# A change to a kernel

A Trainium2 kernel in Tile. Each change is traced through the code before it is run; then its result is given, and at the end why.

## The inputs

From the reference program:

~~~python
D_MODEL = 2048
BATCH = 1
SEQ = 256
DEPTH = 1
S5_WIDTH = D_MODEL // 2
S5_GROUP = 16
S5_GROUPS = S5_WIDTH // S5_GROUP
S5_STATE = 64
S5_DT_MIN = 0.001
S5_DT_MAX = 0.1
DN_HEADS = 8
DN_DK = 128
DN_DV = 128
DN_QK_WIDTH = DN_HEADS * DN_DK
DN_V_WIDTH = DN_HEADS * DN_DV
DN_CONV = 4
DN_CHUNK = 64
DN_DT_MIN = 0.001
DN_DT_MAX = 0.1
FFN_DIM = 5632
FFN_CONV = 3
NORM_EPS = 1e-6
OFF_U = S5_WIDTH
OFF_QKV = OFF_U + 2 * DN_QK_WIDTH + DN_V_WIDTH
OFF_Z = OFF_QKV + DN_V_WIDTH
OFF_BETA = OFF_Z + DN_HEADS
OFF_ALPHA = OFF_BETA + DN_HEADS
OFF_GS = OFF_ALPHA + D_MODEL
N_IN = OFF_GS + D_MODEL
SPLITS = [OFF_U, OFF_QKV, OFF_Z, OFF_BETA, OFF_ALPHA, OFF_GS]
kernel_name = "hybrid_s5_gdn_convffn"
~~~

The reference program's inputs, by name, type and shape:

~~~text
x: float32 [1, 256, 2048]
mix_norm_w: float32 [1, 2048]
w_in: float32 [1, 2048, 9232]
s5_log_dt: float32 [1, 64]
s5_a_re: float32 [1, 64, 64]
s5_a_im: float32 [1, 64, 64]
s5_b_re: float32 [1, 64, 64, 16]
s5_b_im: float32 [1, 64, 64, 16]
s5_c_re: float32 [1, 64, 16, 64]
s5_c_im: float32 [1, 64, 16, 64]
s5_d: float32 [1, 1024]
s5_glu_w: float32 [1, 1024, 4096]
dn_conv_w: float32 [1, 4, 3072]
dn_a_log: float32 [1, 8]
dn_dt_bias: float32 [1, 8]
dn_norm_w: float32 [1, 128]
dn_proj_w: float32 [1, 1024, 2048]
w_out: float32 [1, 2048, 2048]
ffn_norm_w: float32 [1, 2048]
ffn_up: float32 [1, 2048, 11264]
ffn_conv_w: float32 [1, 3, 11264]
ffn_down: float32 [1, 5632, 2048]
final_norm_w: float32 [2048]
~~~

## The kernel

This version passes the check below. Parts that the changes do not touch are left out, as marked.

~~~python
import math
from contextlib import ExitStack
import numpy as np
import concourse.bass as bass
import concourse.tile as tile
from concourse import mybir
from concourse._compat import with_exitstack
F32 = mybir.dt.float32
F32R = mybir.dt.float32r
AF = mybir.ActivationFunctionType
ALU = mybir.AluOpType
AX = mybir.AxisListType
PSUM = bass.MemoryType.PSUM
T = 256
D = 2048
KD = D // 128
S5W = 1024
NCT = S5W // 128
NQ = 32
M2 = T // 2
H = 8
# ... lines 22 to 24 left out
EPS = 1e-6
MAGIC = 1.5 * 2.0 ** 23
TWO_PI = 2.0 * math.pi
C1 = 6.28125
C2 = 1015.0 / 524288.0
C3 = float(np.float32(TWO_PI - C1 - C2))
PI_IN = 3.1415925
TURN = 6.2831850
RATES = (1.5, 1.0, 2.0)
_C = {}
def _consts():
    cols = []
    off = 0
    def add(name, a):
        nonlocal off
        _C[name] = (off, off + a.shape[1])
        off += a.shape[1]
        cols.append(a.astype(np.float32))
    p = np.arange(128)
    r = p % 64
# ... lines 45 to 53 stand in the diff
    add("i2", (r[:, None] == c[None, :]))
    add("neg", np.where(c[None, :] >= r[:, None], 0.0, -1e30))
    add("m1", ((r[:, None] % 2 == 0) & (c[None, :] == r[:, None] + 1)))
    for b in (2, 4, 8, 16, 32):
        rb, cb = r[:, None] // b, c[None, :] // b
        add(f"m{b}", (rb % 2 == 1) & (cb == rb - 1))
    second = off
    add("tri", (p[:, None] <= p[None, :]) & same)
    add("suf", (p[:, None] > p[None, :]) & same)
    add("par0", np.repeat((par == 0)[:, None], 128, 1))
    add("par1", np.repeat((par == 1)[:, None], 128, 1))
# ... lines 65 to 77 stand in the diff
    w_in, glu_w, dn_proj_w, w_out = w_in[0], s5_glu_w[0], dn_proj_w[0], w_out[0]
    ffn_up, ffn_down = ffn_up[0], ffn_down[0]
    base = ctx.enter_context(tc.tile_pool(name="base", bufs=1))
    wp = ctx.enter_context(tc.tile_pool(name="wp", bufs=2))
    ev = ctx.enter_context(tc.tile_pool(name="ev", bufs=2))
    pmm = ctx.enter_context(tc.tile_pool(name="pmm", bufs=4, space=PSUM))
    paux = ctx.enter_context(tc.tile_pool(name="paux", bufs=4, space=PSUM))
    def aux():
        return paux.tile([128, 512], F32, tag="aux", name="aux")
    recent = {}
    extra = []
    turn = [0]
    def load_split(w, kc, kk, c0, ncol):
        turn[0] += 1
        wr = wp.tile([128, kk, ncol], F32, tag="wr", name="wr", bufs=3)
# ... lines 93 to 95 left out
        with tc.high_priority(offset=3000):
            SP.dma_start(wr, w[kc * 128:(kc + kk) * 128, c0:c0 + ncol].rearrange("(k p) c -> p k c", p=128))
        with tc.high_priority(offset=2000):
            A.copy(wh, wr)
            recent["split"] = V.tensor_tensor(wl, wr, f32(wh), op=ALU.subtract)
        return wh, wl
    def stream(w, kt, c0, ncol, acts, on_tile, first_ct=None, halves=True):
        nt = ncol // 128
        ct0 = c0 // 128 if first_ct is None else first_ct
        kk = min(kt, 1024 // ncol)
        ps = [pmm.tile([128, 512], F32, tag="mm", name="mm") for _ in range(nt)]
        for kc in range(0, kt, kk):
            wh, wl = load_split(w, kc, kk, c0, ncol)
            for k in range(kk):
                kg = kc + k
                first, last = kg == 0, kg == kt - 1
                for j in range(nt):
                    cs = slice(j * 128, (j + 1) * 128)
                    if halves:
                        PE.matmul(ps[j], wh[:, k, cs], acts[:, kg, :], start=first, stop=False)
                    else:
                        PE.matmul(ps[j][:, :T], wh[:, k, cs], acts[:, kg, :T], start=first, stop=False)
                        PE.matmul(ps[j][:, :T], wh[:, k, cs], acts[:, kg, T:], start=False, stop=False)
                    PE.matmul(ps[j][:, :T], wl[:, k, cs], acts[:, kg, :T], start=False, stop=last)
            yield
        for j in range(nt):
            on_tile(ct0 + j, ps[j])
    def stream_tok(w, kt, c0, acts, on_block, col0=None, tail=0):
        ps = [pmm.tile([128, 512], F32, tag="mm", name="mm") for _ in range(2)]
        def mms(kc, wt, h):
            wh, wl = wt
            for k in range(2):
# ... lines 128 to 130 left out
                PE.matmul(ps[h], hi, wh[:, k, :], start=(kg == 0), stop=False)
                PE.matmul(ps[h], hi, wl[:, k, :], start=False, stop=False)
                PE.matmul(ps[h], lo, wh[:, k, :], start=False, stop=(kg == kt - 1))
        c = c0 if col0 is None else col0
        late = []
        for kc in range(0, kt, 2):
            wt = load_split(w, kc, 2, c0, 512)
# ... lines 138 to 147 left out
    def evac(ps, dst):
        tmp = ev.tile([128, T], F32, tag="evt", name="evt")
        A.copy(tmp, ps[:, T:])
        V.tensor_tensor(dst, ps[:, :T], tmp, op=ALU.add)
    def split(src, hi, lo):
        A.copy(hi, src)
        V.tensor_tensor(lo, src, f32(hi), op=ALU.subtract)
    def chain(*gens):
        for g in gens:
            yield from g
    def blocks(w, kt, c0, c1, acts, on_tile, first_ct=None, halves=True):
        for c in range(c0, c1, 256):
            yield from stream(w, kt, c, 256, acts, on_tile,
                              None if first_ct is None else first_ct + (c - c0) // 128, halves)
    def blocks_tok(w, kt, c0, c1, acts, on_block):
        for c in range(c0, c1, 512):
            yield from stream_tok(w, kt, c, acts, on_block, c - c0)
    def drive(main, aux_gen=None, rate=1.0):
        acc = 0.0
        for _ in main:
            if aux_gen is not None:
                acc += rate
                while acc >= 1.0:
                    acc -= 1.0
                    next(aux_gen, None)
# ... lines 173 to 194 stand in the diff
    ident = C("ident")
    V.memset(half_pi, math.pi / 2)
    V.memset(mh, -0.5)
    p2stack = ExitStack()
    p2 = p2stack.enter_context(tc.tile_pool(name="p2", bufs=1))
    kq = p2.tile([128, 2, 4, 4, 2, 64], F32, name="kq")
    vv = p2.tile([128, 4, 4, 2, 64], F32, name="vv")
    zt = p2.tile([128, 4, 4, 2, 64], F32, name="zt")
    ustack = ExitStack()
# ... lines 204 to 279 stand in the diff
    lo_t = s5.tile([128, NQ, 16], F32, name="lo_t")
    hi_t = s5.tile([128, NQ, 8], F32, name="hi_t")
# ... lines 282 to 293 stand in the diff
        V.scalar_tensor_tensor(hl, n0, -C1, th, op0=ALU.mult, op1=ALU.add)
        V.scalar_tensor_tensor(hl, n0, -C2, hl, op0=ALU.mult, op1=ALU.add)
        V.tensor_scalar(ll, n0, -C3, None, op0=ALU.mult)
        yield
        hk, nk, lk, ang = (sl(256).rearrange("p (j q) -> p j q", j=8) for _ in range(4))
        for j in range(8):
            V.tensor_scalar(hk[:, j], hl, float(2 ** j), None, op0=ALU.mult)
            V.tensor_scalar(lk[:, j], ll, float(2 ** j), None, op0=ALU.mult)
        yield
        V.tensor_scalar(nk, hk, 1.0 / TWO_PI, MAGIC, op0=ALU.mult, op1=ALU.add)
        V.tensor_scalar(nk, nk, MAGIC, None, op0=ALU.subtract)
        V.scalar_tensor_tensor(hk, nk, -C1, hk, op0=ALU.mult, op1=ALU.add)
# ... lines 306 to 308 left out
        V.tensor_tensor(ang, hk, lk, op=ALU.add)
        V.tensor_scalar(ang, ang, PI_IN, -PI_IN, op0=ALU.min, op1=ALU.max)
        yield
        ab, sn, cs, sh = (sl(32) for _ in range(4))
        V.scalar_tensor_tensor(ab, ang[:, 0], -1.0, ang[:, 0], op0=ALU.mult, op1=ALU.max)
        A.activation(sn, ang[:, 0], AF.Sin)
        A.activation(cs, ab, AF.Sin, bias=half_pi, scale=-1.0)
        A.activation(sh, ang[:, 0], AF.Sin, scale=0.5)
        tn = nk
        V.tensor_scalar(tn, ang, 1.0 / TWO_PI, None, op0=ALU.mult)
        for tab, j0, nb in ((lo_t, 1, 4), (hi_t, 5, 3)):
            V.memset(tab[:, :, 0:1], 0.0)
            for k in range(nb):
                n = 2 ** k
                V.tensor_tensor(tab[:, :, n:2 * n], tab[:, :, :n], tn[:, j0 + k, :, None].to_broadcast([128, NQ, n]), op=ALU.add)
            wrap = sl(NQ * 2 ** nb).rearrange("p (q n) -> p q n", q=NQ)
            V.tensor_scalar(wrap, tab, MAGIC, None, op0=ALU.add)
            V.tensor_scalar(wrap, wrap, MAGIC, None, op0=ALU.subtract)
            V.tensor_tensor(tab, tab, wrap, op=ALU.subtract)
# ... lines 328 to 330 left out
        with tc.issue_after(recent["split"].ins):
            V.tensor_tensor(ar, mag, cs, op=ALU.mult)
        V.tensor_tensor(ai, mag, sn, op=ALU.mult)
        V.tensor_tensor(m2, mag, mag, op=ALU.mult)
        nr, t0, den = sl(32), sl(32), sl(32)
        V.tensor_tensor(t0, sh, sh, op=ALU.mult)
        V.scalar_tensor_tensor(t0, t0, 2.0, mag, op0=ALU.mult, op1=ALU.mult)
        V.scalar_tensor_tensor(nr, mag, -1.0, t0, op0=ALU.add, op1=ALU.subtract)
        V.tensor_tensor(den, lr, lr, op=ALU.mult)
        V.tensor_tensor(t0, li, li, op=ALU.mult)
        V.tensor_tensor(den, den, t0, op=ALU.add)
        V.reciprocal(den, den)
        yield
        V.tensor_tensor(cr, nr, lr, op=ALU.mult)
        V.tensor_tensor(t0, ai, li, op=ALU.mult)
        V.tensor_tensor(cr, cr, t0, op=ALU.add)
        V.tensor_tensor(cr, cr, den, op=ALU.mult)
        V.tensor_tensor(ci, ai, lr, op=ALU.mult)
        V.tensor_tensor(t0, nr, li, op=ALU.mult)
        V.tensor_tensor(ci, ci, t0, op=ALU.subtract)
        V.tensor_tensor(ci, ci, den, op=ALU.mult)
        yield
        t1 = s5.tile([128, NQ, 16], F32, tag="tmp", name="t1", bufs=2)
        t2 = s5.tile([128, NQ, 16], F32, tag="tmp", name="t2", bufs=2)
        def cmul(o, i, f_re, f_im):
            fr = f_re[:, :, None].to_broadcast([128, NQ, 16])
            fi = f_im[:, :, None].to_broadcast([128, NQ, 16])
            V.tensor_tensor(t1, i[0], fr, op=ALU.mult)
            V.tensor_tensor(t2, i[1], fi, op=ALU.mult)
            V.tensor_tensor(o[0], t1, t2, op=ALU.subtract)
# ... lines 361 to 365 left out
        bni = [bn[:, i] for i in range(2)]
        bbi = [sl(512).rearrange("p (q h) -> p q h", q=NQ) for _ in range(2)]
        yield from cmul(bbi, bni, cr, ci)
        yield from cmul(bni, bbi, ar, ai)
        bm = p1.tile([128, 2, NQ, 2, 2, 16], F32, tag="g16a", name="bm")
        with tc.issue_after(mag_pow.ins):
            G.memset(bm, 0.0)
        for i in range(2):
            for e, src in enumerate((bni[i], bbi[i])):
                for r in range(2):
                    A.copy(bm[64 * r:64 * r + 64, i, :, e, r, :], src[64 * r:64 * r + 64])
        yield
        for c in range(NCT):
            ps = aux()
            for s in range(2):
                for i in range(2):
                    o = 256 * s + 128 * i
                    PE.transpose(ps[:, o:o + 128], bm[:, i, 4 * c + 2 * s:4 * c + 2 * s + 2].rearrange("p q e r h -> p (q e r h)"), ident)
# ... lines 384 to 403 stand in the diff
            t1 = s5.tile([128, 16, 32], F32, tag="tmp", name="t1", bufs=2)
            t2 = s5.tile([128, 16, 32], F32, tag="tmp", name="t2", bufs=2)
            fr = ar[:, q, None].to_broadcast([128, 16, 32])
            fi = ai[:, q, None].to_broadcast([128, 16, 32])
            V.tensor_tensor(t1, cv[0][:, q], fr, op=ALU.mult)
            V.tensor_tensor(t2, cv[1][:, q], fi, op=ALU.mult)
            V.tensor_tensor(cv[2][:, q], t1, t2, op=ALU.add)
            yield
            V.tensor_tensor(t1, cv[1][:, q], fr, op=ALU.mult)
            V.tensor_tensor(t2, cv[0][:, q], fi, op=ALU.mult)
            V.tensor_tensor(cv[3][:, q], t1, t2, op=ALU.subtract)
            yield
        G.memset(ht, 0.0)
        ps = aux()
        for c in range(NCT):
            for pr in range(4):
                q = 4 * c + pr
                for i in range(2):
                    PE.matmul(ps[32 * pr:32 * pr + 32, 32 * c:32 * c + 32],
                              bm[:, i, q, 1].rearrange("p r h -> p (r h)"), cv[i][:, q],
                              start=(i == 0), stop=(i == 1), tile_position=(0, 32 * pr))
        for pr in range(4):
            A.copy(ht[32 * pr:32 * pr + 32, :, 32 * pr:32 * pr + 32],
                   ps[32 * pr:32 * pr + 32, :256].rearrange("p (c s) -> p c s", c=NCT))
        yield
    def s5_tile(c):
        scr = s5.tile([128, 4, 1024], F32, tag="scr", name="scr")
        av, bv, zv, wv = (scr[:, i, :].rearrange("p (q i m) -> p q i m", q=4, i=2) for i in range(4))
        tab = s5.tile([128, 2, 4, M2], F32, tag="tab", name="tab")
        tn = s5.tile([128, 4, 8, 16], F32, tag="tmp", name="tn", bufs=2)
        rn = s5.tile([128, 4, 8, 16], F32, tag="tmp", name="rn", bufs=2)
        q4 = slice(4 * c, 4 * c + 4)
        V.tensor_tensor(tn, hi_t[:, q4, :, None].to_broadcast([128, 4, 8, 16]),
                        lo_t[:, q4, None, :].to_broadcast([128, 4, 8, 16]), op=ALU.add)
        V.tensor_scalar(rn, tn, MAGIC, None, op0=ALU.add)
        V.scalar_tensor_tensor(tn, rn, MAGIC, tn, op0=ALU.subtract, op1=ALU.subtract)
        V.scalar_tensor_tensor(rn, tn, -1.0, tn, op0=ALU.mult, op1=ALU.max)
        A.activation(tab[:, 0].rearrange("p q m -> p (q m)"), rn.rearrange("p q a b -> p (q a b)"), AF.Sin,
                     bias=half_pi, scale=-TURN)
        A.activation(tab[:, 1].rearrange("p q m -> p (q m)"), tn.rearrange("p q a b -> p (q a b)"), AF.Sin, scale=-TURN)
        yield
        for pr in range(4):
            ps = aux()
            s, b = pr // 2, pr % 2
            rows = slice(64 * b, 64 * b + 64)
            for i in range(2):
                PE.matmul(ps[:, 128 * i:128 * i + 128], bx[rows, c, s, i, :], us[rows, c, s, :], start=True, stop=True)
            pv = ps[:, :256].rearrange("p (i m) -> p i m", i=2)
            V.tensor_tensor(av[:, pr], pv, tab[:, 0, pr, None, :].to_broadcast([128, 2, M2]), op=ALU.mult)
            V.tensor_tensor(bv[:, pr], pv, tab[:, 1, pr, None, :].to_broadcast([128, 2, M2]), op=ALU.mult)
            yield
        V.tensor_tensor(zv[:, :, 0], av[:, :, 0], bv[:, :, 1], op=ALU.add)
        V.tensor_tensor(zv[:, :, 1], av[:, :, 1], bv[:, :, 0], op=ALU.subtract)
        yield
        for pr in range(4):
            m2 = col[:, 2, 4 * c + pr:4 * c + pr + 1].to_broadcast([128, M2])
# ... lines 460 to 463 left out
        X = s5.tile([128, 2, 4, M2 + 1], F32, tag="X", name="X")
        G.memset(X[:, :, :, 0:1], 0.0)
        V.tensor_tensor(av, wv, tab[:, 0, :, None, :].to_broadcast([128, 4, 2, M2]), op=ALU.mult)
        yield
        V.tensor_tensor(bv, wv, tab[:, 1, :, None, :].to_broadcast([128, 4, 2, M2]), op=ALU.mult)
        yield
        V.tensor_tensor(X[:, 0, :, 1:], av[:, :, 0], bv[:, :, 1], op=ALU.subtract)
        V.tensor_tensor(X[:, 1, :, 1:], bv[:, :, 0], av[:, :, 1], op=ALU.add)
        yield
        ps = aux()
        for e in range(2):
            for pr in range(4):
                for i in range(2):
                    PE.matmul(ps[32 * pr:32 * pr + 32, M2 * e:M2 * (e + 1)],
                              ct_[:, (2 if e == 0 else 0) + i, c, 32 * pr:32 * pr + 32], X[:, i, pr, e:e + M2],
                              start=(i == 0), stop=(e == 1 and i == 1), skip_group_check=True,
                              tile_position=(0, 32 * pr))
            if e == 0:
                PE.matmul(ps[:, :M2], ht[:, c, :], u[:, c, 0, :], start=False, stop=True, skip_group_check=True)
        uc = u[:, c].rearrange("p e m -> p (e m)")
        V.scalar_tensor_tensor(uc, uc, cd[:, c:c + 1], ps[:, :T], op0=ALU.mult, op1=ALU.add)
        yield
    def s5_all():
        yield from s5_prep()
# ... lines 488 to 494 stand in the diff
                for b in range(2):
                    for e in range(2):
                        pr = 2 * s + b
                        G.dma_start(us[64 * b + 32 * e:64 * b + 32 * e + 32, cs, s, :], u[32 * pr:32 * pr + 32, cs, e, :])
    def chunked(t, hd):
        return t[:, :, hd % 4, hd // 4, :]
    def by_chunk(ap):
        return ap.rearrange("p (n s) -> p n s", n=4)
    def on_qkv(ct, ps):
# ... lines 504 to 524 stand in the diff
    s5stack.close()
    rstack = ExitStack()
    rp_ = rstack.enter_context(tc.tile_pool(name="rp", bufs=1, side="right"))
    ys5 = rp_.tile([128, NCT, 2 * T], F32R, name="ys5")
    ydn = rp_.tile([128, H, 2 * T], F32R, name="ydn")
    g2 = rp_.tile([128, 2, D], F32, name="g2")
    with tc.issue_after(recent["sig"].ins):
        for c in range(NCT):
            y = ev.tile([128, T], F32, tag="cacc", name="yg")
            last = A.activation(y.rearrange("p (m e) -> p m e", e=2), u[:, c].rearrange("p e m -> p m e"), AF.Gelu)
            split(y, ys5[:, c, :T], ys5[:, c, T:])
    ustack.close()
    dn = p2stack.enter_context(tc.tile_pool(name="dn", bufs=1))
    gt = dn.tile([128, 16], F32, name="gt")
    bt = dn.tile([128, 16], F32, name="bt")
    eg = dn.tile([128, 4, 16], F32, name="eg")
    neg_eg = dn.tile([128, 16], F32, name="neg_eg")
    dtab = dn.tile([128, 16, 64], F32, name="dtab")
    st = dn.tile([128, 2, 4, 128], F32, name="st")
    cst2 = dn.tile([128, NCONST_B - NCONST_A], F32, name="cst2")
    sums = dn.tile([128, 4, 128], F32, tag="vn", name="sums")
    same = dn.tile([128, 128], F32, tag="sq", name="same", bufs=2)
    vec = dn.tile([128, 2, H], F32, name="vec")
    SP.dma_start(cst2, consts[:, NCONST_A:NCONST_B])
    SP.dma_start(sums.rearrange("p i n -> p (i n)"), consts[:, NCONST_B:NCONST_B + 512])
    SP.dma_start(same, consts[:, NCONST_B + 512:])
    SP.dma_start(vec[:, 0], dn_a_log[0:1].to_broadcast([128, H]))
    SP.dma_start(vec[:, 1], dn_dt_bias[0:1].to_broadcast([128, H]))
    def K(name):
        a, b = _C[name]
        return cst2[:, a - NCONST_A:b - NCONST_A]
    def stream_ba():
        ps = pmm.tile([128, 512], F32, tag="mm", name="mm")
        for kc in range(0, KD, 8):
            wr = wp.tile([128, 8, 16], F32, tag="wr", name="wr", bufs=3)
            SP.dma_start(wr, w_in[kc * 128:(kc + 8) * 128, 5120:5136].rearrange("(k p) c -> p k c", p=128))
            wb = wp.tile([128, 8, 128], F32R, tag="wh", name="wb")
            G.memset(f32(wb[:, :, 32:]), 0.0)
            split(wr, wb[:, :, :16], wb[:, :, 16:32])
            for k in range(8):
                PE.matmul(ps, wb[:, k, :], hbuf[:, kc + k, :], start=(kc + k == 0), stop=(kc + k == KD - 1))
            yield
        with tc.issue_after(last.ins):
            decays(ps)
    def decays(ps):
# ... lines 570 to 575 stand in the diff
        for n in range(4):
# ... lines 577 to 583 stand in the diff
        V.tensor_tensor(xa, pv[:, :, 1, :], vec[:, 1:2].to_broadcast([128, 4, H]), op=ALU.add)
        V.tensor_scalar(m, xa, 0.0, None, op0=ALU.max)
        V.scalar_tensor_tensor(ab, xa, -1.0, xa, op0=ALU.mult, op1=ALU.max)
        A.activation(e, ab, AF.Exp, scale=-1.0)
        V.tensor_scalar(t, e, 2.0, None, op0=ALU.add)
        V.reciprocal(t, t)
        V.tensor_tensor(s, e, t, op=ALU.mult)
        V.tensor_tensor(s2, s, s, op=ALU.mult)
        V.tensor_scalar(p, s2, 1.0 / 17.0, None, op0=ALU.mult)
        for n in (15, 13, 11, 9, 7, 5, 3):
            V.scalar_tensor_tensor(p, p, 1.0 / n, s2, op0=ALU.add, op1=ALU.mult)
        V.scalar_tensor_tensor(p, p, 1.0, s, op0=ALU.add, op1=ALU.mult)
        V.scalar_tensor_tensor(m, p, 2.0, m, op0=ALU.mult, op1=ALU.add)
        g4, b4 = (a.rearrange("p (n h) -> p n h", n=4) for a in (gt, bt))
        for g in range(2):
            r, hs = slice(64 * g, 64 * g + 64), slice(4 * g, 4 * g + 4)
            V.reciprocal(b4[r], b[r, :, hs])
            V.scalar_tensor_tensor(g4[r], m[r, :, hs], -1.0, na[r, :, hs].to_broadcast([64, 4, 4]), op0=ALU.mult, op1=ALU.mult)
        pc = aux()
        for i in range(4):
            PE.matmul(pc[:, 16 * i:16 * (i + 1)], sums[:, i, :], gt, start=True, stop=True)
        gc = dn.tile([128, 16], F32, name="gc")
# ... lines 606 to 608 left out
        for q in range(2):
            gb = gc[:, 8 * q:8 * q + 8, None].to_broadcast([128, 8, 64])
            dg = dn.tile([128, 8, 64], F32, tag="vs", name="dg", bufs=2)
            V.tensor_tensor(dg, K("i2")[:, None, :].to_broadcast([128, 8, 64]), gb, op=ALU.mult)
            pd = aux()
            PE.matmul(pd, same, dg.rearrange("p h c -> p (h c)"), start=True, stop=True)
            t = dn.tile([128, 8, 64], F32, tag="o", name="t", bufs=2)
            V.tensor_tensor(t, pd.rearrange("p (h c) -> p h c", h=8), gb, op=ALU.subtract)
            V.tensor_tensor(t, t, K("neg")[:, None, :].to_broadcast([128, 8, 64]), op=ALU.add)
# ... lines 618 to 620 left out
    def bc4(ap, n):
        return ap[:, :, None].to_broadcast([ap.shape[0], 4, n])
# ... lines 623 to 625 left out
    def dn_pre(n):
        i4 = slice(4 * n, 4 * n + 4)
        sm = dn.tile([128, 6, 8], F32, tag="sm", name="sm", bufs=4)
        ssq, rp, brk, f_ = (sm[:, i] for i in range(4))
        ke = dn.tile([128, 4, 128], F32, tag="ke", name="ke", bufs=3)
        for i in range(2):
            ps = aux()
            for h in range(4):
                PE.transpose(ps[:, 128 * h:128 * (h + 1)], kq[:, i, n, h].rearrange("p g s -> p (g s)"), ident)
            sq = dn.tile([128, 128], F32, tag="sq", name="sq", bufs=2)
            for h in range(4):
                A.activation(sq, ps[:, 128 * h:128 * (h + 1)], AF.Square, accum_out=ssq[:, 4 * i + h:4 * i + h + 1])
            if i == 0:
                for h in range(4):
                    A.activation(ke[:, h], ps[:, 128 * h:128 * (h + 1)], AF.Copy, scale=eg[:, 1, 4 * n + h:4 * n + h + 1])
            yield
        V.tensor_scalar(ssq, ssq, EPS, None, op0=ALU.add)
        G.tensor_tensor(rp, ssq, K("pw"), op=ALU.pow)
# ... lines 644 to 646 left out
        ps = aux()
        for h in range(4):
            for g in range(2):
                PE.matmul(ps[64 * g:64 * g + 64, 128 * h:128 * (h + 1)], kq[:, 0, n, h, g], kq[:, :, n, h, g],
                          start=True, stop=True)
        par = n % 2
        tm = dn.tile([128, 4, 64], F32, tag=f"tm{par}", name="tm")
        at = dn.tile([128, 4, 64], F32, tag="at", name="at", bufs=3)
        xm = dn.tile([128, 4, 64], F32, tag="xm", name="xm", bufs=3)
        nm = dn.tile([128, 4, 64], F32, tag=f"nm{par}", name="nm")
        pm = dn.tile([128, 4, 64], F32, tag=f"pm{par}", name="pm")
# ... lines 658 to 662 left out
        def cb(name):
            return K(name)[:, None, :].to_broadcast([128, 4, 64])
        def mm(lhs, rhs):
            ps = aux()
            for h in range(4):
                for g in range(2):
                    r = slice(64 * g, 64 * g + 64)
                    PE.matmul(ps[r, 64 * h:64 * (h + 1)], lhs[r, h, :], rhs[r, h, :], start=True, stop=True)
            return h4(ps[:, :256])
        V.tensor_tensor(xm, tm, cb("m1"), op=ALU.mult)
        V.tensor_tensor(xm, cb("i2"), xm, op=ALU.subtract)
        V.transpose(cat(nm), cat(xm))
        yield
        for b in (2, 4, 8, 16, 32):
            V.tensor_tensor(pm, mm(tm, nm), cb(f"m{b}"), op=ALU.mult)
            yield
            if b < 32:
                V.tensor_tensor(nm, nm, mm(xm, pm), op=ALU.subtract)
# ... lines 681 to 686 left out
        ps = aux()
# ... lines 688 to 693 left out
    def dn_loop(n):
        sm, ke, at, xm, vs = held.pop(n)
        _, rp, brk, f_, so, tt = (sm[:, i] for i in range(6))
# ... lines 697 to 714 left out
        ps = aux()
# ... lines 716 to 733 left out
        ps = aux()
# ... lines 735 to 742 left out
        sq = dn.tile([128, 128], F32, tag="sq", name="sq", bufs=2)
# ... lines 744 to 754 left out
        ps = aux()
# ... lines 756 to 779 left out
        V.tensor_tensor(g, g, ps, op=ALU.mult)
    def on_b(c0, h, ps):
        tmp = ev.tile([128, 512], F32, tag="wide", name="wide", bufs=1)
        A.activation(tmp, ps, AF.Sigmoid)
        g = g1[:, h, c0:c0 + 512]
        V.tensor_tensor(g, g, tmp, op=ALU.mult)
    drive(stream_ba())
    dng = dn_all()
    drive(chain(blocks_tok(w_in, KD, 7184, 9232, hbuf, gate(g2)), blocks_tok(glu_w, 8, 0, D, ys5, on_a),
                blocks_tok(glu_w, 8, D, 2 * D, ys5, on_b)), dng, RATES[2])
    drain(dng)
    p2stack.close()
    mg = p1stack.enter_context(tc.tile_pool(name="mgp", bufs=1)).tile([128, KD, 2 * T], F32R, name="mg")
    def on_dp(c0, h, ps):
        g, m = g2[:, h, c0:c0 + 512], g1[:, h, c0:c0 + 512]
        V.tensor_tensor(g, g, ps, op=ALU.mult)
        V.tensor_tensor(m, m, g, op=ALU.add)
        pt = aux()
        for j in range(4):
            PE.transpose(pt[:, 128 * j:128 * (j + 1)], g1[:, h, c0 + 128 * j:c0 + 128 * (j + 1)], ident)
        c = c0 // 128
        split(h4(pt), mg[:, c:c + 4, 128 * h:128 * (h + 1)], mg[:, c:c + 4, T + 128 * h:T + 128 * (h + 1)])
    drive(blocks_tok(dn_proj_w, 8, 0, D, ydn, on_dp))
    rstack.close()
    fs = ctx.enter_context(tc.tile_pool(name="fs", bufs=1, side="right"))
    x1 = fs.tile([128, 2, D], F32, name="x1")
    h2 = base.tile([128, KD, 2 * T], F32R, tag="h", name="h2")
# ... lines 807 to 809 left out
    ones = fs.tile([128, 128], F32, name="ones")
    fnw = fs.tile([128, D], F32, name="fnw")
    sqs = fs.tile([128, 512], F32, name="sqs")
    V.memset(ones, 1.0)
    for h in range(2):
        SP.dma_start(x1[:, h, :], x[h * 128:(h + 1) * 128, :])
    def residual(c0, h, ps):
        b = c0 // 512
        xs = x1[:, h, c0:c0 + 512]
        V.tensor_tensor(xs, ps, xs, op=ALU.add)
        A.activation(sqs, xs, AF.Square, accum_out=ssx[:, h, b:b + 1])
    def on_out(c0, h, ps):
        residual(c0, h, ps)
        pt = aux()
        for j in range(4):
            PE.transpose(pt[:, 128 * j:128 * (j + 1)], x1[:, h, c0 + 128 * j:c0 + 128 * (j + 1)], ident)
        for j in range(4):
            ct = c0 // 128 + j
            w = cmix[:, 112 + ct:113 + ct]
            hi = h2[:, ct, 128 * h:128 * (h + 1)]
            A.activation(hi, pt[:, 128 * j:128 * (j + 1)], AF.Copy, scale=w)
            V.scalar_tensor_tensor(h2[:, ct, T + 128 * h:T + 128 * (h + 1)], pt[:, 128 * j:128 * (j + 1)], w, f32(hi), op0=ALU.mult, op1=ALU.subtract)
    def token_scale(h):
        V.tensor_reduce(rr[:, h:h + 1], ssx[:, h, :], axis=AX.X, op=ALU.add)
        V.tensor_scalar(rr[:, h:h + 1], rr[:, h:h + 1], 1.0 / D, EPS, op0=ALU.mult, op1=ALU.add)
        G.tensor_tensor(rr[:, 2 + h:3 + h], rr[:, h:h + 1], mh[:, :1], op=ALU.pow)
    for c in range(0, D, 512):
        drive(stream_tok(w_out, KD, c, mg, on_out))
# ... lines 838 to 840 left out
    for h in range(2):
        V.tensor_scalar(dg[:, h, :], ident, rr[:, 2 + h:3 + h], None, op0=ALU.mult)
    pt = aux()
    PE.matmul(pt[:, :T], ones, dg.rearrange("p h c -> p (h c)"), start=True, stop=True)
    V.tensor_copy(r2b, pt[:, :T])
    p1stack.close()
    fl = ctx.enter_context(tc.tile_pool(name="fl", bufs=1))
    ac = fl.tile([128, NFF, 2 * T], F32R, name="ac")
    extra.append(fl)
    def conv3(ct, ps, dst):
        pad = ev.tile([128, 3 + T], F32, tag="pad", name="pad")
        G.memset(pad[:, :2], 0.0)
        tmp = ev.tile([128, T], F32, tag="evt", name="evt")
        evac(ps, tmp)
        V.tensor_tensor(pad[:, 2:2 + T], tmp, r2b, op=ALU.mult)
        A.activation(dst, pad[:, 2:2 + T], AF.Copy, scale=cff[:, 2, ct:ct + 1])
        for k in (1, 0):
            V.scalar_tensor_tensor(dst, pad[:, k:k + T], cff[:, k, ct:ct + 1], dst, op0=ALU.mult, op1=ALU.add)
    sil = {}
    def on_up(ct, ps):
        if ct < NFF:
            a = fl.tile([128, T], F32, tag="upa", name="upa", bufs=4)
            conv3(ct, ps, a)
            A.activation(a, a, AF.Silu)
            sil[ct] = a
        else:
            v = ev.tile([128, T], F32, tag="cacc", name="upv")
            conv3(ct, ps, v)
            V.tensor_tensor(v, sil.pop(ct - NFF), v, op=ALU.mult)
            split(v, ac[:, ct - NFF, :T], ac[:, ct - NFF, T:])
    for c in range(0, FF, 256):
        drive(stream(ffn_up, KD, c, 256, h2, on_up))
        drive(stream(ffn_up, KD, FF + c, 256, h2, on_up))
    SP.dma_start(fnw, final_norm_w.rearrange("(o d) -> o d", o=1).to_broadcast([128, D]))
    def on_down(c0, h, ps):
        residual(c0, h, ps)
        xs = x1[:, h, c0:c0 + 512]
        V.tensor_tensor(xs, xs, fnw[:, c0:c0 + 512], op=ALU.mult)
        if c0 == D - 512:
            token_scale(h)
            for q in range(4):
                yo = x1[:, h, 512 * q:512 * (q + 1)]
                if q % 2 == 0:
                    V.tensor_scalar(yo, yo, rr[:, 2 + h:3 + h], None, op0=ALU.mult)
                else:
                    A.activation(yo, yo, AF.Copy, scale=rr[:, 2 + h:3 + h])
# ... lines 887 to 895 stand in the diff
    from concourse import mybir as _mybir
# ... lines 897 to 904 stand in the diff
    with _tile.TileContext(nc) as tc:
        hybrid_trunk(tc, *args)
    r = _run(nc, [arrays], core_ids=[0])
    return r.results[0]["out_0_dram"]
~~~

## The check

Each version is built for the chip and then run in the instruction-level simulator with its race detector on. The run must end, and the outputs must be finite and agree with the reference within bounds. A version can fail by a data race, a semaphore race, a deadlock, NaN or inf, wrong values, a read of memory that it has not written, or a refusal by the build. The simulator fills memory that was never written with NaN and refuses most reads of bytes that still belong to an earlier tile. Tile gives a tile its slot at its first write; tiles of one tag take their slots in the order in which the code first writes them, while other ready work may be reordered; a deadlock over slots is found when the kernel is built.

## Change 1, to the kernel above

~~~diff
--- before.py
+++ after.py
@@ -45,9 +45,8 @@
     par = p // 64
     c = np.arange(64)
     same = par[:, None] == par[None, :]
-    g = (p // 16) % 2
     add("ident", np.eye(128))
-    add("rm", np.stack([g == 0, g == 1, -(g == 0).astype(np.float32), -(g == 1).astype(np.float32)], 1))
+    add("e4", (p % 32 == 0)[:, None])
     first = off
     add("sel", (p[:, None] % 16 == np.arange(16)[None, :]) & (p[:, None] < 32))
     add("pw", np.stack([np.full(128, 0.5)] * 4 + [np.full(128, -0.5)] * 4, 1))
@@ -65,13 +64,14 @@
     add("same", same)
     return first, second, np.ascontiguousarray(np.concatenate(cols, 1))
 NCONST_A, NCONST_B, _CONST = _consts()
+_W = (128, 9, 264, 96)
+COLS = [(sum(_W[:i]), sum(_W[:i + 1])) for i in range(4)]
+NCOL_A, NCOL_B, NCOL = (COLS[i][1] for i in (1, 2, 3))
 def f32(ap):
     return ap.bitcast(F32)
 @with_exitstack
-def hybrid_trunk(ctx: ExitStack, tc: tile.TileContext, x, mix_norm_w, w_in, s5_log_dt, s5_a_re, s5_a_im,
-                 s5_b_re, s5_b_im, s5_c_re, s5_c_im, s5_d, s5_glu_w, dn_conv_w, dn_a_log, dn_dt_bias,
-                 dn_norm_w, dn_proj_w, w_out, ffn_norm_w, ffn_up, ffn_conv_w, ffn_down, final_norm_w,
-                 consts, out):
+def hybrid_trunk(ctx: ExitStack, tc: tile.TileContext, x, x_t, cols, s5_bc, w_in, s5_glu_w, dn_a_log, dn_dt_bias,
+                 dn_proj_w, w_out, ffn_up, ffn_down, final_norm_w, consts, out):
     nc = tc.nc
     V, A, G, PE, SP = nc.vector, nc.scalar, nc.gpsimd, nc.tensor, nc.sync
     x, out = x[0], out[0]
@@ -173,22 +173,27 @@
     def drain(gen):
         for _ in gen:
             pass
-    cmix = base.tile([128, 128], F32, name="cmix")
-    cd = base.tile([128, 9], F32, name="cd")
-    cff = base.tile([128, 3, 88], F32, name="cff")
+    pcol = base.tile([128, NCOL_B], F32, name="pcol")
+    cmix, cd, cff = (pcol[:, a:b] for a, b in COLS[:3])
+    cff = cff.rearrange("p (k c) -> p k c", k=3)
     cst = base.tile([128, NCONST_A], F32, name="cst")
     half_pi = base.tile([128, 1], F32, name="half_pi")
     mh = base.tile([128, 2], F32, name="mh")
+    rs = base.tile([128, 2], F32, name="rs")
+    rb = base.tile([128, T], F32, name="rb")
     hbuf = base.tile([128, KD, 2 * T], F32R, tag="h", name="h1")
     p1stack = ExitStack()
     p1 = p1stack.enter_context(tc.tile_pool(name="p1", bufs=1))
-    xt = p1.tile([128, 2, D], F32, tag="g16a", name="xt")
-    A.dma_start(cst, consts[:, :NCONST_A])
+    xt = p1.tile([128, KD, T], F32, tag="g16a", name="xt")
+    xv = x_t.rearrange("(k p) t -> p k t", p=128)
     with tc.high_priority(offset=10000):
-        for q in range(2):
-            for h in range(2):
-                cs = slice(1024 * q, 1024 * (q + 1))
-                SP.dma_start(xt[:, h, cs], x[h * 128:(h + 1) * 128, cs])
+        SP.dma_start(xt[:, 0:2], xv[:, 0:2])
+        A.dma_start(pcol[:, :NCOL_A], cols[:, :NCOL_A])
+        A.dma_start(xt[:, 2:4], xv[:, 2:4])
+        for k in range(4, KD, 4):
+            A.dma_start(xt[:, k:k + 4], xv[:, k:k + 4])
+        A.dma_start(cst, consts[:, :NCONST_A])
+        A.dma_start(pcol[:, NCOL_A:], cols[:, NCOL_A:NCOL_B])
     def C(name):
         a, b = _C[name]
         return cst[:, a:b]
@@ -204,76 +209,55 @@
     u = ustack.enter_context(tc.tile_pool(name="up", bufs=1)).tile([128, NCT, 2, M2], F32, name="u")
     s5stack = ExitStack()
     s5 = s5stack.enter_context(tc.tile_pool(name="s5", bufs=1))
+    prm = s5.tile([128, NCOL - NCOL_B], F32, name="prm")
+    lr, li, ldt = prm[:, :32], prm[:, 32:64], prm[:, 64:96]
+    A.dma_start(prm, cols[:, NCOL_B:])
     scr0 = s5.tile([128, 4096], F32, tag="scr", name="scr0")
     pos = [0]
     def sl(n, *dims):
         a = scr0[:, pos[0]:pos[0] + n]
         pos[0] += n
         return a
-    nat = s5.tile([32, 3, 128], F32, tag="tmp", name="nat", bufs=2)
-    ldt2 = s5.tile([32, 2], F32, name="ldt2")
-    A.dma_start(nat[:, 0, :], s5_a_re[0].rearrange("(q r) p -> q (r p)", r=2))
-    A.dma_start(nat[:, 1, :], s5_a_im[0].rearrange("(q r) p -> q (r p)", r=2))
-    A.dma_start(ldt2, s5_log_dt[0].rearrange("(q r) -> q r", r=2))
-    with tc.tile_pool(name="ld", bufs=1) as ld:
-        r1 = ld.tile([128, 128], F32, name="r1")
-        r2 = ld.tile([9, 128], F32, name="r2")
-        r3 = ld.tile([88, 3, 128], F32, name="r3")
-        A.dma_start(r1[96:112, :], mix_norm_w[0].rearrange("(c p) -> c p", p=128))
-        A.dma_start(r1[112:128, :], ffn_norm_w[0].rearrange("(c p) -> c p", p=128))
-        A.dma_start(r1[:96, :], dn_conv_w[0].rearrange("k (c p) -> (k c) p", p=128))
-        ss = ld.tile([128, 2, 2], F32, name="ss")
-        rs = ld.tile([128, 2], F32, name="rs")
-        sq = vv.rearrange("p (a n) h g s -> p a (n h g s)", a=2)
-        V.tensor_copy(nat[:, 2, :].rearrange("q (r p) -> q r p", r=2), ldt2[:, :, None].to_broadcast([32, 2, 64]))
+    eb, dt, lrdt, mag, th = (sl(32) for _ in range(5))
+    ones = zt.rearrange("p n h g s -> p (n h g s)")[:, :128]
+    dg0 = zt.rearrange("p n h g s -> p (n h g s)")[:, 128:384]
+    sqx = kq.rearrange("p i n h g s -> p (i n h g s)")
+    tot = vv.rearrange("p n h g s -> p (n h g s)")[:, :T]
+    G.memset(ones, 1.0)
+    G.memset(eb, math.e)
+    def split_x(k):
+        w = cmix[:, 96 + k:97 + k]
+        A.activation(hbuf[:, k, :T], xt[:, k], AF.Copy, scale=w)
+        V.scalar_tensor_tensor(hbuf[:, k, T:], xt[:, k], w, f32(hbuf[:, k, :T]), op0=ALU.mult, op1=ALU.subtract)
+    def norm_x():
         ps = aux()
-        for i in range(3):
-            PE.transpose(ps[:, 32 * i:32 * (i + 1)], nat[:, i, :], ident[:32, :32])
-        prm = sl(96)
-        V.tensor_copy(prm, ps[:, :96])
-        lr, li, ldt = prm[:, :32], prm[:, 32:64], prm[:, 64:96]
+        for k in range(KD):
+            split_x(k)
+            if k % 2:
+                A.activation(sqx[:, T * (k - 1):T * (k + 1)], xt[:, k - 1:k + 1].rearrange("p k t -> p (k t)"), AF.Square)
+            if k % 4 == 3:
+                for j in range(4):
+                    PE.matmul(ps[32 * j:32 * j + 32, :T], ones[:, :32], sqx[:, T * (k - 3 + j):T * (k - 2 + j)], start=(k == 3),
+                              stop=(k == KD - 1), skip_group_check=True, tile_position=(0, 32 * j))
+            yield
+        V.tensor_copy(tot, ps[:, :T])
         ps = aux()
-        PE.transpose(ps[:, :128], r1, ident)
-        V.tensor_copy(cmix, ps[:, :128])
-        for q in range(2):
-            cs = slice(1024 * q, 1024 * (q + 1))
-            A.activation(sq[:, 0], xt[:, 0, cs], AF.Square, accum_out=ss[:, q, 0:1])
-            V.scalar_tensor_tensor(sq[:, 1], xt[:, 1, cs], 1.0, xt[:, 1, cs], op0=ALU.mult, op1=ALU.mult, accum_out=ss[:, q, 1:2])
-        V.tensor_tensor(rs, ss[:, 0], ss[:, 1], op=ALU.add)
-        V.tensor_scalar(rs, rs, 1.0 / D, EPS, op0=ALU.mult, op1=ALU.add)
-        rs_pow = G.tensor_tensor(rs, rs, mh, op=ALU.pow)
-        eb, dt, lrdt, mag, th = (sl(32) for _ in range(5))
-        G.memset(eb, math.e)
-        with tc.issue_after(rs_pow.ins):
-            G.tensor_tensor(dt, eb, ldt, op=ALU.pow)
-        for q in range(4):
-            cs = slice(512 * q, 512 * (q + 1))
-            V.tensor_scalar(xt[:, 0, cs], xt[:, 0, cs], rs[:, 0:1], None, op0=ALU.mult)
-            A.activation(xt[:, 1, cs], xt[:, 1, cs], AF.Copy, scale=rs[:, 1:2])
-        for k in range(KD):
-            if k % 2 == 0:
-                ps = aux()
-            pk = ps[:, T * (k % 2):T * (k % 2 + 1)]
-            for h in range(2):
-                PE.transpose(pk[:, h * 128:(h + 1) * 128], xt[:, h, k * 128:(k + 1) * 128], ident)
-            A.activation(hbuf[:, k, :T], pk, AF.Copy, scale=cmix[:, 96 + k:97 + k])
-            last = V.scalar_tensor_tensor(hbuf[:, k, T:], pk, cmix[:, 96 + k:97 + k], f32(hbuf[:, k, :T]), op0=ALU.mult, op1=ALU.subtract)
-            if k == 11:
-                with tc.issue_after(last.ins):
-                    V.tensor_tensor(lrdt, lr, dt, op=ALU.mult)
-                    V.tensor_tensor(th, li, dt, op=ALU.mult)
-                mag_pow = G.tensor_tensor(mag, eb, lrdt, op=ALU.pow)
-        A.dma_start(r2[:8, :], s5_d[0].rearrange("(c p) -> c p", p=128))
-        A.dma_start(r2[8:9, :], dn_norm_w)
-        for k in range(3):
-            A.dma_start(r3[:, k, :], ffn_conv_w[0, k].rearrange("(c p) -> c p", p=128))
+        for h in range(2):
+            PE.matmul(ps[:, h:h + 1], tot[:, 128 * h:128 * (h + 1)], C("e4"), start=True, stop=True)
+        V.tensor_scalar(rs, ps[:, :2], 1.0 / D, EPS, op0=ALU.mult, op1=ALU.add)
+        G.tensor_tensor(rs, rs, mh, op=ALU.pow)
+        yield
+        for h in range(2):
+            V.tensor_scalar(dg0[:, 128 * h:128 * (h + 1)], ident, rs[:, h:h + 1], None, op0=ALU.mult)
         ps = aux()
-        PE.transpose(ps[:, 128:137], r2, ident[:9, :9])
-        for k in range(3):
-            PE.transpose(ps[:, 144 + 88 * k:144 + 88 * (k + 1)], r3[:, k, :], ident[:88, :88])
-        with tc.issue_after(last.ins):
-            V.tensor_copy(cd, ps[:, 128:137])
-            V.tensor_copy(cff, ps[:, 144:144 + 264].rearrange("p (k c) -> p k c", k=3))
+        PE.matmul(ps[:, :T], ones, dg0, start=True, stop=True)
+        A.copy(rb, ps[:, :T])
+        G.tensor_tensor(dt, eb, ldt, op=ALU.pow)
+        yield
+        V.tensor_tensor(lrdt, lr, dt, op=ALU.mult)
+        V.tensor_tensor(th, li, dt, op=ALU.mult)
+        recent["mag"] = G.tensor_tensor(mag, eb, lrdt, op=ALU.pow)
+        yield
     bx = s5.tile([128, NCT, 2, 2, 128], F32, name="bx")
     ct_ = s5.tile([128, 4, NCT, 128], F32, name="ct")
     ht = s5.tile([128, NCT, 128], F32, name="ht")
@@ -282,12 +266,9 @@
     col = s5.tile([128, 5, NQ], F32, name="col")
     us = s5.tile([128, NCT, 2, M2], F32, name="us")
     def s5_prep():
+        mag_pow = recent["mag"]
         bn = s5.tile([128, 2, NQ, 16], F32, tag="X", name="bn")
-        bv = [s5_b_re[0].rearrange("(q r) p h -> r p q h", r=2), s5_b_im[0].rearrange("(q r) p h -> r p q h", r=2)]
-        with tc.issue_after(mag_pow.ins):
-            for i in range(2):
-                for r in range(2):
-                    G.dma_start(bn[64 * r:64 * r + 64, i], bv[i][r])
+        SP.dma_start(bn.rearrange("p i q h -> p i (q h)"), s5_bc[:, :2])
         n0, hl, ll = sl(32), sl(32), sl(32)
         V.tensor_scalar(n0, th, 1.0 / TWO_PI, MAGIC, op0=ALU.mult, op1=ALU.add)
         V.tensor_scalar(n0, n0, MAGIC, None, op0=ALU.subtract)
@@ -384,20 +365,14 @@
             A.copy(bx[:, c].rearrange("p s i n -> p (s i n)"), ps)
             if c % 2:
                 yield
-        cn = s5.tile([128, 2, NCT, 64], F32, tag="scr", name="cn")
-        G.dma_start(cn[:, 0], s5_c_re[0].rearrange("(c g) h p -> (g h) c p", c=NCT))
-        G.dma_start(cn[:, 1], s5_c_im[0].rearrange("(c g) h p -> (g h) c p", c=NCT))
-        ce = s5.tile([128, NCT, 2, 64], F32, tag="tab", name="ce")
-        rm = C("rm")
+        cn = s5.tile([128, 2, NQ, 16], F32, tag="tab", name="cn")
+        SP.dma_start(cn.rearrange("p i q h -> p i (q h)"), s5_bc[:, 2:])
+        G.memset(ct_[:, :2], 0.0)
         for i in range(2):
             for r in range(2):
-                V.tensor_scalar(ce[:, :, r, :], cn[:, i], rm[:, 2 * i + r:2 * i + r + 1], None, op0=ALU.mult)
-            for c4 in range(2):
-                ps = aux()
-                for c in range(4):
-                    PE.transpose(ps[:, 128 * c:128 * (c + 1)], ce[:, 4 * c4 + c].rearrange("p r h -> p (r h)"), ident)
-                A.copy(ct_[:, i, 4 * c4:4 * c4 + 4].rearrange("p c s -> p (c s)"), ps)
-            yield
+                A.activation(ct_[64 * r:64 * r + 64, i].rearrange("p c (q r h) -> p (c q) r h", q=4, r=2)[:, :, r], cn[64 * r:64 * r + 64, i],
+                             AF.Copy, scale=1.0 - 2.0 * i)
+        yield
         cv = [ct_[:, i].rearrange("p c (q s) -> p (c q) s", q=4) for i in range(4)]
         for q0 in range(0, NQ, 16):
             q = slice(q0, q0 + 16)
@@ -488,7 +463,8 @@
         for c in range(NCT):
             yield from s5_tile(c)
     def on_u(ct, ps):
-        A.copy(u[:, ct].rearrange("p e m -> p m e"), ps[:, :T].rearrange("p (m e) -> p m e", e=2))
+        V.tensor_tensor(u[:, ct].rearrange("p e m -> p m e"), ps[:, :T].rearrange("p (m e) -> p m e", e=2),
+                        rb.rearrange("p (m e) -> p m e", e=2), op=ALU.mult)
         if ct % 4 == 3:
             cs = slice(ct - 3, ct + 1)
             for s in range(2):
@@ -504,21 +480,28 @@
         c = ct - 8
         pad = ev.tile([128, 3 + T], F32, tag="pad", name="pad")
         G.memset(pad[:, :3], 0.0)
-        A.copy(pad[:, 3:], ps[:, :T])
+        V.tensor_tensor(pad[:, 3:], ps[:, :T], rb, op=ALU.mult)
         acc = ev.tile([128, T], F32, tag="cacc", name="cacc")
-        A.activation(acc, ps[:, :T], AF.Copy, scale=cmix[:, 72 + c:73 + c])
+        A.activation(acc, pad[:, 3:], AF.Copy, scale=cmix[:, 72 + c:73 + c])
         for k in (2, 1, 0):
             V.scalar_tensor_tensor(acc, pad[:, k:k + T], cmix[:, 24 * k + c:24 * k + c + 1], acc, op0=ALU.mult, op1=ALU.add)
         A.activation(chunked(kq[:, 1 - c // 8] if c < 16 else vv, c % 8), by_chunk(acc), AF.Silu)
     def on_z(ct, ps):
-        recent["silu"] = A.activation(chunked(zt, ct - 32), by_chunk(ps[:, :T]), AF.Silu)
-    s5g = s5_all()
-    drive(chain(stream(w_in, KD, 0, 512, hbuf, on_u, halves=False), stream(w_in, KD, 512, 512, hbuf, on_u, halves=False)), s5g, RATES[0])
+        tmp = ev.tile([128, T], F32, tag="evt", name="evt")
+        V.tensor_tensor(tmp, ps[:, :T], rb, op=ALU.mult)
+        A.activation(chunked(zt, ct - 32), by_chunk(tmp), AF.Silu)
+    nx = norm_x()
+    for _ in range(4):
+        next(nx)
+    s5g = chain(nx, s5_all())
+    drive(stream(w_in, KD, 0, 512, hbuf, on_u, halves=False), nx, 2.0)
+    drain(nx)
+    drive(chain(stream(w_in, KD, 512, 512, hbuf, on_u, halves=False)), s5g, RATES[0])
     drive(chain(blocks(w_in, KD, 1024, 4096, hbuf, on_qkv, halves=False), blocks(w_in, KD, 4096, 5120, hbuf, on_z, halves=False)), s5g, RATES[1])
     g1 = p1.tile([128, 2, D], F32, tag="g16a", name="g1")
     def gate(dst):
         def f(c0, h, ps):
-            recent["sig"] = A.activation(dst[:, h, c0:c0 + 512], ps, AF.Sigmoid)
+            recent["sig"] = A.activation(dst[:, h, c0:c0 + 512], ps, AF.Sigmoid, scale=rs[:, h:h + 1])
         return f
     drive(blocks_tok(w_in, KD, 5136, 7184, hbuf, gate(g1)), s5g, RATES[1])
     drain(s5g)
@@ -570,6 +553,7 @@
         bap = ev.tile([128, T], F32, tag="cacc", name="bap")
         A.copy(bap[:32], ps[:32, T:])
         V.tensor_tensor(bap[:32], ps[:32, :T], bap[:32], op=ALU.add)
+        V.tensor_tensor(bap[:32], bap[:32], rb[:32], op=ALU.mult)
         na = dn.tile([128, 1, H], F32, name="na")
         A.activation(na[:, 0], vec[:, 0], AF.Exp)
         pt = aux()
@@ -577,7 +561,7 @@
             for g in range(2):
                 PE.matmul(pt[64 * g:64 * g + 64, 16 * n:16 * (n + 1)], bap[:32, 64 * n:64 * n + 64], K("sel")[:32], start=True, stop=True)
         pv = pt[:, :64].rearrange("p (n s e) -> p n s e", n=4, s=2)
-        w = dn.tile([128, 9, 4, H], F32, name="w")
+        w = dn.tile([128, 16, 4, H], F32, tag="o", name="w", bufs=2)
         xa, m, ab, e, s, s2, p, t, b = (w[:, i] for i in range(9))
         A.activation(b, pv[:, :, 0, :], AF.Exp, scale=-1.0)
         V.tensor_scalar(b, b, 1.0, None, op0=ALU.add)
@@ -887,9 +871,27 @@
                 SP.dma_start(out[128 * h:128 * (h + 1), 512 * q:512 * (q + 1)], yo)
     for c in range(0, D, 512):
         drive(stream_tok(ffn_down, NFF, c, ac, on_down, tail=3 if c == D - 512 else 0))
-_INS = ["x", "mix_norm_w", "w_in", "s5_log_dt", "s5_a_re", "s5_a_im", "s5_b_re", "s5_b_im", "s5_c_re", "s5_c_im",
-        "s5_d", "s5_glu_w", "dn_conv_w", "dn_a_log", "dn_dt_bias", "dn_norm_w", "dn_proj_w", "w_out", "ffn_norm_w",
-        "ffn_up", "ffn_conv_w", "ffn_down", "final_norm_w"]
+_INS = ["x", "x_t", "cols", "s5_bc", "w_in", "s5_glu_w", "dn_a_log", "dn_dt_bias", "dn_proj_w", "w_out", "ffn_up",
+        "ffn_down", "final_norm_w"]
+def lay_out(inputs):
+    a = {n: np.asarray(v) for n, v in inputs.items()}
+    def by_row(v):
+        return v.reshape(-1, 128).T
+    def by_pair(v):
+        return v.reshape(NQ, 128).T
+    def by_state(v):
+        return v.reshape(NQ, 2, 64, 16).transpose(1, 2, 0, 3).reshape(128, 1, NQ * 16)
+    log_dt = np.broadcast_to(a["s5_log_dt"][0][:, None], (64, 64))
+    a["x_t"] = a["x"][0].T
+    a["cols"] = np.concatenate(
+        [by_row(a["dn_conv_w"][0]), by_row(a["mix_norm_w"][0]), by_row(a["ffn_norm_w"][0]), by_row(a["s5_d"][0]),
+         by_row(a["dn_norm_w"][0]), by_row(a["ffn_conv_w"][0]), by_pair(a["s5_a_re"][0]), by_pair(a["s5_a_im"][0]),
+         by_pair(log_dt)], 1)
+    a["s5_bc"] = np.concatenate(
+        [by_state(a["s5_b_re"][0]), by_state(a["s5_b_im"][0]),
+         by_state(a["s5_c_re"][0].transpose(0, 2, 1)), by_state(a["s5_c_im"][0].transpose(0, 2, 1))], 1)
+    a["consts"] = _CONST
+    return {n: np.ascontiguousarray(a[n]) for n in _INS + ["consts"]}
 def kernel(**inputs):
     import concourse.bacc as _bacc
     import concourse.tile as _tile
@@ -897,8 +899,7 @@
     from concourse.bass_utils import run_bass_kernel_spmd as _run
     nc = _bacc.Bacc("TRN2", target_bir_lowering=False, num_devices=1)
     arrays, args = {}, []
-    for name in _INS + ["consts"]:
-        a = _CONST if name == "consts" else np.ascontiguousarray(inputs[name])
+    for name, a in lay_out(inputs).items():
         arrays[f"in_{name}_dram"] = a
         args.append(nc.dram_tensor(f"in_{name}_dram", a.shape, _mybir.dt.from_np(a.dtype), kind="ExternalInput").ap())
     args.append(nc.dram_tensor("out_0_dram", (1, T, D), F32, kind="ExternalOutput").ap())
~~~

### Trace

1. The diff, in order.
   - `_consts`: `rm` (4 columns) becomes `e4` (1 column).
   - Module: `_W`, `COLS`, `NCOL_*`; a new signature.
   - Base pool: `pcol` holds `cmix`, `cd`, `cff`; `rs` and `rb` are added.
   - `xt` becomes `[128, KD, T]`, same tag `g16a`; DMAs move.
   - s5 pool: `prm` is new; `nat`, `ldt2` and pool `ld` go. `norm_x` borrows `zt`, `kq`, `vv`.
   - `s5_prep`: `bn` and `cn` arrive by SP; `ct_` is built by memset and copies.
   - `on_u`, `on_qkv`, `on_z`, `gate`, `decays`: scaling by `rb` or `rs`; `w` moves to tag `o`.
   - Drive order; `lay_out` and the argument list.

2. Column tables. `_W = (128, 9, 264, 96)` gives ranges 0-128, 128-137, 137-401, 401-497, so `NCOL_A=137`, `NCOL_B=401`, `NCOL=497`. `cols` stacks 96+16+16 = 128, 8+1 = 9, 3*88 = 264 and 3*32 = 96 columns. `dn_conv_w` row k*24+c becomes column 24k+c, which is what `cmix[:, 72 + c:73 + c]` names at k=3. `ffn_conv_w` gives 88k+c, matching `cff[:, k, ct:ct + 1]`. `by_pair` puts group 2q+r, state p at row 64r+p, column q, the layout the old transposes made. The list comprehension runs at module level, so `_W` is visible.

3. Arguments. `_INS` is x, x_t, cols, s5_bc, w_in, s5_glu_w, dn_a_log, dn_dt_bias, dn_proj_w, w_out, ffn_up, ffn_down, final_norm_w; consts and out follow. The signature has the same fifteen names in that order. `x_t` is `(2048, 256)` and is not indexed by `[0]`. No mismatch.

4. Does `norm_x` give the right sums? At k=1 `sqx[:, 0:512]` is written, at k=3 `sqx[:, 512:1024]`; then j=0..3 multiply `ones[:, :32]` by blocks 0..3 into partitions 32j..32j+31. At k=15 blocks 12..15 end the groups. Each j owns one quadrant of one bank and starts only at k=3. The Trainium skill's PSUM page says one `first_mm` clears the bank over the quadrants it writes, and that groups in different quadrants of one bank are independent, so nothing clears a neighbour. All 128 partitions are written before `V.tensor_copy(tot, ps[:, :T])`. `e4` picks rows 0, 32, 64, 96, one per j, so `ps[:, h]` is the full sum for token 128h+m. The second `start=True` clears bits, not column 0's data. Operands are F32, M=128, N=1; the output is an fp32 column.

5. `rs` = (sum/D + EPS)^-0.5, with `mh` memset on V beforehand. `dg0` is two diagonals; `ones` transposed times `dg0` leaves in column n the factor of token n on every partition. `rb` is right along the free dimension, `rs` along the partition dimension. GpSimd touches only SBUF here.

6. Is `rb` written, in code order, before `on_u` reads it? Four `next(nx)` calls do k=0..3. `stream` with ncol 512 has kk=2 and eight yields; each is followed by two nexts. Trip 0 reads hbuf k=0,1, written. Trip 3 reads k=6,7 after 10 nexts (k up to 9). Trip 7 reads 14,15 after 18 nexts. `on_tile` runs once the eighth yield's two nexts are done, at 20. `rb` is written in next 18, `mag` in 19, and 20 ends the generator. Closed: `recent["mag"]` also exists before `s5_prep` starts, since `drain(nx)` precedes the second stream.

7. Can the four mm banks lock against aux? Stream 1 holds all four until `rb`; `rb` needs only aux tiles and PE matmuls written before stream 2's. The first aux `ps` stays open across k, one slot of four, and its readers follow in the same generator. No cycle.

8. Borrowed storage. `kq`, `vv`, `zt` get real data only in `on_qkv` and `on_z`, written later; the overlap is within one tile object, so Tile orders those writes behind the PE and V reads. `sqx` spans 4096 floats, exactly `kq`. `ones` and `dg0` are floats 0-383 of 2048. The later name `ones` in `fs` rebinds the closure only after `norm_x` has ended.

9. `s5_prep`. Does the new `ct_` equal the old? Row 64r+p, column 32q+16r+h of tile c takes `cn[64r+p, i, 4c+q, h]`, group 8c+2q+r, with sign `1.0 - 2.0 * i`. The old mask kept groups with parity r and negated i=1. Equal. Columns of the other parity come from `G.memset(ct_[:, :2], 0.0)`, ordered by the overlap. `cn` is 1024 floats, as `tab` is; its readers precede the first `tab` write. `bm` takes `xt`'s slot after the last Square and splits.

10. Does `s5_tile` meet unwritten `us`? In the second stream `s5g` gets 12 nexts; the printed yields of `s5_prep` already number about that before `ct_`, so no tile starts early. `on_u` at ct=3 and 7 writes `us` beforehand.

11. Scaled readers. `pad[:, 3:]` holds ps*rb and `acc` reads it, so all four taps are scaled. `on_z` scales before Silu. `gate` uses `rs[:, h:h+1]` with tokens on partitions. `bap[:32]` and `rb[:32]` both start at partition 0. Every V op has at most one PSUM input. `stream_ba` and both gates are thus covered. `recent["silu"]` has no printed reader; left-out lines are not judged.

12. Slots of tag `o`: `w` is 512 floats, as `t` is. q=0 takes the second slot, q=1 waits for `w`, whose last printed reader writes `gt`/`bt` ahead of it. No cycle.

13. Space in the s5 phase, in bytes: base 36064, wp 28672 (if wh and wl have two slots each), ev 8256, p1 16384, p2 32768, u 8192, s5 77856 with `prm` 384; sum 208192 against about 212,800. Fits. In the dn phase base grows 1056 and dn loses 1152. The FFN phase grows 1056 on a total whose tail tiles are left out; that total cannot be formed.

14. Weighing: no certain fault emerged. The riskiest new access is `on_u` reading `rb` and the stream reading `hbuf` while `norm_x` still runs; `drive(stream(w_in, KD, 0, 512, hbuf, on_u, halves=False), nx, 2.0)` after four nexts keeps the writer ahead. Residual doubt lies in the FFN space and unseen lines. The forecast is a pass.

Verdict before the run: it passes the check (chance of passing: 84 in 100).

### Result

The version passed the check.

## Why change 1 passed

A near version read memory that it had not written, or went out of bounds:

~~~text
RuntimeError: Attempt to read data for sbuf tensor h1_76 (id: 12) accessed memory that's uninitialized
~~~

From that version to this one:

~~~diff
--- before.py
+++ after.py
@@ -492,5 +492,6 @@
         A.activation(chunked(zt, ct - 32), by_chunk(tmp), AF.Silu)
     nx = norm_x()
-    next(nx)
+    for _ in range(4):
+        next(nx)
     s5g = chain(nx, s5_all())
     drive(stream(w_in, KD, 0, 512, hbuf, on_u, halves=False), nx, 2.0)
~~~

The most fragile place is the overlap of the first `stream` with `norm_x`, which writes `hbuf` while the matmuls read it. `drive` runs a whole trip of `stream` before it advances `nx`. Trip 0 reads k=0 and 1; trip i reads 2i and 2i+1. `for _ in range(4): next(nx)` means 4+2i advances precede trip i, so k up to 3+2i is already written in code order. `on_u` runs after 20 advances; `rb` is written in the 18th.

The near version had a single `next(nx)`: trip 0 then read `hbuf[:, 1]` with only k=0 written. Its message names `h1`, the tile behind `hbuf`, as uninitialized, which fits; the exact instruction is not named, so trip 0 is the likely one. By the same count every trip would lack k=2i+1, and `on_u` would come after 17 advances, before `rb` (not run to that point).

The rule comes from the message and from the order of the code: bytes must be written before a matmul reads them. A write later in code order cannot supply an earlier read.

On a chip. No chip run of this version is shown, and a pass in the simulator leaves that open.

The trace in hindsight. No step that bears on the result is false; step 8 names V reads of the borrowed tiles, but in `norm_x` V only writes them and only PE reads them. Step 6 decided it: four advances, then two per trip, recounted as 10 before trip 3, 18 before trip 7 and 20 before `on_tile`; the near version's failure lies exactly there. Step 10 counted the yields only loosely: ten printed yields precede `ct_` and five more follow before `ht`, so 12 advances cannot start a tile even without the hidden ones. Step 13's 208192 bytes rests on an assumed two slots for `wh` and `wl`, whose lines are left out. The pass settles the open doubt on FFN space, and the unread `recent["silu"]` caused no failure.

To carry over. When a producer generator is interleaved with a consumer that runs one trip before each advance, count the producer's advances before the first trip, a middle one and the final callback, and compare them with the indices each reads.
